# Earlier issue of expert 1's weight loads into the raw buffer slot shared with the routing phase

A Trainium2 kernel in raw Bass, reviewed for correctness before it was run.

## The reference

~~~python
import math
import jax, jax.numpy as jnp
from jax import lax
import numpy as np
D_MODEL = 1024
BATCH = 1
SEQ = 512
DEPTH = 1
N_MIXERS = 2
EPS = 1e-6
POOL_WINDOWS = (2, 4, 8, 16)
POOL_GROUPS = 4
POOL_GC = D_MODEL // POOL_GROUPS
MLSTM_HEADS = 8
MLSTM_DV = D_MODEL // MLSTM_HEADS
MLSTM_DQK = MLSTM_DV // 2
QK_W = MLSTM_HEADS * MLSTM_DQK
V_W = MLSTM_HEADS * MLSTM_DV
IN_W = 2 * QK_W + 2 * V_W + 2 * MLSTM_HEADS
CONV_K = 4
CHUNK = 64
N_GROUPS = 4
EXPERTS_PER_GROUP = 4
N_EXPERTS = N_GROUPS * EXPERTS_PER_GROUP
TOP_K = 2
D_FF_EXPERT = D_MODEL // 2
N_POOL = (DEPTH + N_MIXERS - 1) // N_MIXERS
N_MLSTM = DEPTH // N_MIXERS
kernel_name = "hybrid_pool_mlstm_hmoe"
def rmsnorm(x, g):
    xf = x.astype(jnp.float32)
    y = xf * lax.rsqrt(jnp.mean(xf * xf, axis=-1, keepdims=True) + EPS)
    return (y * g.astype(jnp.float32)).astype(x.dtype)
def pool_mixer(xn, w_pool, scale):
    B, S, D = xn.shape
    xf = xn.astype(jnp.float32)
    cs = jnp.pad(jnp.cumsum(xf, axis=1), ((0, 0), (1, 0), (0, 0)))
    t = jnp.arange(S, dtype=jnp.float32)
    outs = []
    for g, w in enumerate(POOL_WINDOWS):
        sl = slice(g * POOL_GC, (g + 1) * POOL_GC)
        c = cs[..., sl]
        upper = c[:, 1:]
        lower = jnp.pad(c[:, :S + 1 - w], ((0, 0), (w - 1, 0), (0, 0)))
        count = jnp.minimum(t + 1.0, float(w))
        outs.append((upper - lower) / count[None, :, None] - xf[..., sl])
    pooled = jnp.stack(outs, axis=2).astype(xn.dtype)
    y = jnp.einsum('bsgc,gcd->bsgd', pooled, w_pool).reshape(B, S, D)
    return y * scale
def causal_conv(x, w, b):
    C = x.shape[-1]
    y = lax.conv_general_dilated(x, w[:, None, :].astype(x.dtype), window_strides=(1,),
                                 padding=[(CONV_K - 1, 0)],
                                 dimension_numbers=('NWC', 'WIO', 'NWC'),
                                 feature_group_count=C)
    return y + b.astype(x.dtype)
def mlstm_chunkwise(q, k, v, li, lf):
    B, S, H, dk = q.shape
    dv = v.shape[-1]
    L = CHUNK
    NC = S // L
    def chunks4(a):
        return a.reshape(B, NC, L, H, a.shape[-1]).transpose(1, 0, 3, 2, 4)
    def chunks3(a):
        return a.reshape(B, NC, L, H).transpose(1, 0, 3, 2)
    mask = jnp.tril(jnp.ones((L, L), dtype=bool))
    def step(carry, xs):
        C, n, m = carry
        qc, kc, vc, lic, lfc = xs
        b = jnp.cumsum(lfc, axis=-1)
        dmat = jnp.where(mask, b[..., :, None] - b[..., None, :] + lic[..., None, :], -jnp.inf)
        inter = b + m[..., None]
        m_t = jnp.maximum(inter, jnp.max(dmat, axis=-1))
        scores = jnp.einsum('bhtd,bhsd->bhts', qc, kc) * jnp.exp(dmat - m_t[..., None])
        s_inter = jnp.exp(inter - m_t)
        num = (jnp.einsum('bhts,bhsv->bhtv', scores, vc)
               + s_inter[..., None] * jnp.einsum('bhvd,bhtd->bhtv', C, qc))
        den = jnp.sum(scores, axis=-1) + s_inter * jnp.einsum('bhd,bhtd->bht', n, qc)
        h = num / jnp.maximum(jnp.abs(den), jnp.exp(-m_t))[..., None]
        bL = b[..., -1]
        g = bL[..., None] - b + lic
        m_new = jnp.maximum(bL + m, jnp.max(g, axis=-1))
        w_s = jnp.exp(g - m_new[..., None])
        decay = jnp.exp(bL + m - m_new)
        C_new = decay[..., None, None] * C + jnp.einsum('bhs,bhsv,bhsd->bhvd', w_s, vc, kc)
        n_new = decay[..., None] * n + jnp.einsum('bhs,bhsd->bhd', w_s, kc)
        return (C_new, n_new, m_new), h
    init = (jnp.zeros((B, H, dv, dk), jnp.float32), jnp.zeros((B, H, dk), jnp.float32),
            jnp.zeros((B, H), jnp.float32))
    xs = (chunks4(q), chunks4(k), chunks4(v), chunks3(li), chunks3(lf))
    _, hs = lax.scan(step, init, xs)
    return hs.transpose(1, 0, 3, 2, 4).reshape(B, S, H, dv)
def mlstm_mixer(xn, w_in, conv_w, conv_b, b_i, b_f, head_norm, w_out):
    B, S, _ = xn.shape
    H = MLSTM_HEADS
    proj = xn @ w_in
    qk_pre, v, o_pre, gates = jnp.split(proj, [2 * QK_W, 2 * QK_W + V_W, 2 * QK_W + 2 * V_W], axis=-1)
    qk = jax.nn.silu(causal_conv(qk_pre, conv_w, conv_b))
    q = qk[..., :QK_W].reshape(B, S, H, MLSTM_DQK).astype(jnp.float32)
    k = qk[..., QK_W:].reshape(B, S, H, MLSTM_DQK).astype(jnp.float32) * (MLSTM_DQK ** -0.5)
    v = v.reshape(B, S, H, MLSTM_DV).astype(jnp.float32)
    gates = gates.astype(jnp.float32)
    li = gates[..., :H] + b_i.astype(jnp.float32)
    lf = jax.nn.log_sigmoid(gates[..., H:] + b_f.astype(jnp.float32))
    h = mlstm_chunkwise(q, k, v, li, lf)
    h = h * lax.rsqrt(jnp.mean(h * h, axis=-1, keepdims=True) + EPS)
    h = h.reshape(B, S, V_W) * head_norm.astype(jnp.float32)
    h = h * jax.nn.sigmoid(o_pre.astype(jnp.float32))
    return h.astype(xn.dtype) @ w_out
def hier_moe(xn, w_gr, b_gr, w_er, b_er, w_gate, w_up, w_down):
    B, S, D = xn.shape
    T = B * S
    xt = xn.reshape(T, D)
    gl = (xt @ w_gr).astype(jnp.float32) + b_gr.astype(jnp.float32)
    gp = jax.nn.softmax(gl, axis=-1)
    gsel = jnp.argmax(gl, axis=-1)
    pg = jnp.take_along_axis(gp, gsel[:, None], axis=-1)[:, 0]
    el = ((xt @ w_er).astype(jnp.float32) + b_er.astype(jnp.float32)).reshape(T, N_GROUPS, EXPERTS_PER_GROUP)
    el_sel = jnp.take_along_axis(el, gsel[:, None, None], axis=1)[:, 0]
    vals, idx = lax.top_k(el_sel, TOP_K)
    wk = jax.nn.softmax(vals, axis=-1) * pg[:, None]
    eid = gsel[:, None] * EXPERTS_PER_GROUP + idx
    comb = jnp.sum(jax.nn.one_hot(eid, N_EXPERTS, dtype=jnp.float32) * wk[..., None], axis=1)
    comb = comb.astype(xn.dtype)
    y = jnp.zeros((T, D), xn.dtype)
    for g in range(N_GROUPS):
        es = slice(g * EXPERTS_PER_GROUP, (g + 1) * EXPERTS_PER_GROUP)
        hg = jnp.einsum('td,edf->tef', xt, w_gate[es])
        hu = jnp.einsum('td,edf->tef', xt, w_up[es])
        act = jax.nn.silu(hg) * hu * comb[:, es, None]
        y = y + jnp.einsum('tef,efd->td', act, w_down[es])
    return y.reshape(B, S, D)
def setup_inputs(seed: int = 0) -> dict:
    key = jax.random.key(seed)
    ks = jax.random.split(key, 20)
    D = D_MODEL
    f32 = jnp.float32
    nrm = lambda k, shape, s: jax.random.normal(k, shape, f32) * s
    b_f = (jnp.tile(jnp.linspace(3.0, 6.0, MLSTM_HEADS, dtype=f32)[None], (N_MLSTM, 1))
           + nrm(ks[8], (N_MLSTM, MLSTM_HEADS), 0.1))
    return {
        "x": nrm(ks[0], (BATCH, SEQ, D), 1.0),
        "mix_norm": 1.0 + nrm(ks[1], (DEPTH, D), 0.02),
        "pool_w": nrm(ks[2], (N_POOL, POOL_GROUPS, POOL_GC, POOL_GC), POOL_GC ** -0.5),
        "pool_scale": 1.0 + nrm(ks[3], (N_POOL, D), 0.02),
        "w_in": nrm(ks[4], (N_MLSTM, D, IN_W), D ** -0.5),
        "conv_w": nrm(ks[5], (N_MLSTM, CONV_K, 2 * QK_W), CONV_K ** -0.5),
        "conv_b": nrm(ks[6], (N_MLSTM, 2 * QK_W), 0.01),
        "gate_bias_i": nrm(ks[7], (N_MLSTM, MLSTM_HEADS), 0.01),
        "gate_bias_f": b_f,
        "head_norm": 1.0 + nrm(ks[9], (N_MLSTM, V_W), 0.02),
        "w_out": nrm(ks[10], (N_MLSTM, V_W, D), V_W ** -0.5),
        "ffn_norm": 1.0 + nrm(ks[11], (DEPTH, D), 0.02),
        "w_group_router": nrm(ks[12], (DEPTH, D, N_GROUPS), D ** -0.5),
        "b_group_router": nrm(ks[13], (DEPTH, N_GROUPS), 0.01),
        "w_expert_router": nrm(ks[14], (DEPTH, D, N_EXPERTS), D ** -0.5),
        "b_expert_router": nrm(ks[15], (DEPTH, N_EXPERTS), 0.01),
        "w_gate": nrm(ks[16], (DEPTH, N_EXPERTS, D, D_FF_EXPERT), D ** -0.5),
        "w_up": nrm(ks[17], (DEPTH, N_EXPERTS, D, D_FF_EXPERT), D ** -0.5),
        "w_down": nrm(ks[18], (DEPTH, N_EXPERTS, D_FF_EXPERT, D), D_FF_EXPERT ** -0.5),
        "final_norm": 1.0 + nrm(ks[19], (D,), 0.02),
    }
def reference(x, mix_norm, pool_w, pool_scale, w_in, conv_w, conv_b, gate_bias_i, gate_bias_f,
              head_norm, w_out, ffn_norm, w_group_router, b_group_router, w_expert_router,
              b_expert_router, w_gate, w_up, w_down, final_norm):
    h = x
    for i in range(DEPTH):
        j = i // N_MIXERS
        hn = rmsnorm(h, mix_norm[i])
        if i % N_MIXERS == 0:
            h = h + pool_mixer(hn, pool_w[j], pool_scale[j])
        else:
            h = h + mlstm_mixer(hn, w_in[j], conv_w[j], conv_b[j], gate_bias_i[j], gate_bias_f[j],
                                head_norm[j], w_out[j])
        hn = rmsnorm(h, ffn_norm[i])
        h = h + hier_moe(hn, w_group_router[i], b_group_router[i], w_expert_router[i],
                         b_expert_router[i], w_gate[i], w_up[i], w_down[i])
    return rmsnorm(h, final_norm)
_drawn_inputs = setup_inputs
def setup_inputs(seed=0):
    import zlib
    import numpy as np
    out = dict(_drawn_inputs(seed))
    spreads = {}
    factors = {'b_group_router': 7.232,
     'b_expert_router': 19.464,
     'final_norm': 8.014,
     'pool_scale': 3.102,
     'ffn_norm': 3.166}
    for name, (base, spread) in spreads.items():
        noise = np.random.default_rng([zlib.crc32(name.encode()), seed]).standard_normal(out[name].shape)
        drawn = base * np.exp(spread * noise) if base else spread * noise
        out[name] = __import__('jax').numpy.asarray(drawn.astype(out[name].dtype))
    for name, factor in factors.items():
        out[name] = (out[name] * factor).astype(out[name].dtype)
    return out
~~~

## The kernel before

This version passed the check below.

Parts that the change does not touch are left out, as marked.

~~~python
from contextlib import ExitStack
import numpy as np
import concourse.bass as bass
from concourse import mybir
F32 = mybir.dt.float32
F32R = mybir.dt.float32r
F16 = mybir.dt.float16
I32 = mybir.dt.int32
ALU = mybir.AluOpType
ACT = mybir.ActivationFunctionType
AX = mybir.AxisListType
P = 128
EPS = 1e-6
WINDOWS = (2, 4, 8, 16)
TOP_K = 2
FAR = 1e30
FAR_ROW = 2048
BAND_NOW, BAND_PREV, BAND_FIRST, BANDS = 0, 4, 8, 12
IDENT, BEFORE, ONES, SLOT = 0, 1, 2, 3
VEC = 4 * P
DESC, TILE_NO, PAIR, TOKEN = VEC, VEC + 16, VEC + 24, VEC + 28
CONSTS = VEC + 32
def shape_constants(E, T):
    bands = np.zeros((P, BANDS, P), np.float32)
    s, t = np.arange(P)[:, None], np.arange(P)[None, :]
    for g, w in enumerate(WINDOWS):
        eye = (s == t).astype(np.float32)
        now = ((s <= t) & (s > t - w)).astype(np.float32)
        bands[:, BAND_NOW + g] = now / np.float32(w) - eye
        bands[:, BAND_PREV + g] = (s - P > t - w) / np.float32(w)
        bands[:, BAND_FIRST + g] = now / np.minimum(t + 1, w).astype(np.float32) - eye
    c = np.zeros((P, CONSTS), np.float32)
    for n, block in ((IDENT, s == t), (BEFORE, s < t), (ONES, s >= 0), (SLOT, t)):
        c[:, n * P:(n + 1) * P] = block
    c[:, DESC:DESC + E] = E - np.arange(E)
    c[:, TILE_NO:TILE_NO + 8] = np.arange(8)
    for i in range(T // P):
        c[:, PAIR + i] = TOP_K * (i * P + np.arange(P)) - FAR_ROW
        c[:, TOKEN + i] = i * P + np.arange(P) - FAR_ROW
    return bands.reshape(P, BANDS * P), c
def build(nc, x, x_t, router, pool_w, pool_scale, ffn_norm, w_gate, w_up, w_down, final_norm, bands, consts,
          out, G):
    T, D = x.shape
    E, _, F = w_gate.shape
    EPG = E // G
    NT, ND, NF = T // P, D // P, F // P
    GC = D // len(WINDOWS)
    CPG = GC // P
    HALF = D // 2
    NR = G + E
    W = ND * F
    CHUNKS = 4
    C = W // CHUNKS
    BUFS = 4
    STEP = 3 * CHUNKS
    OV = TOP_K * T // P - 1
    assert E % 2 == 0 and NF * D == W and HALF == 512 and F == 512 and CPG == 2 and C == 2 * F == D
    SPARE_BANK = 2
    DVE_HOTS = 6
    STEP0_HOTS = 12
    assert TOP_K * T <= FAR_ROW // 2 and BUFS == CHUNKS
    rows_dram = nc.dram_tensor("normed_rows", (T, D), F32, kind="Internal").ap()
    parts = nc.dram_tensor("expert_parts", (TOP_K * T, D), F32, kind="Internal").ap()
    with ExitStack() as ctx:
        def sb(name, shape, dt=F32):
            return ctx.enter_context(nc.sbuf_tensor(name, shape, dt))
        def sem(name):
            return ctx.enter_context(nc.semaphore(name))
        bank = [ctx.enter_context(nc.psum_tensor(f"bank{i}", [P, 512], F32)) for i in range(8)]
        raw = sb("raw", [P, 2, 3, W])
        w_hi = sb("w_hi", [P, BUFS, C], F32R)
        w_lo = sb("w_lo", [P, BUFS, C], F32R)
        h = sb("h", [P, NT, D])
        gx = sb("gx", [P, 2, D])
        x_hi = sb("x_hi", [P, ND, P], F32R)
        x_lo = sb("x_lo", [P, ND, P], F32R)
        sil = sb("sil", [P, F])
        act = sb("act", [P, F])
        act_hi = sb("act_hi", [P, NF, P], F32R)
        act_lo = sb("act_lo", [P, NF, P], F32R)
        yrow = sb("yrow", [P, 2, D])
        cst = sb("cst", [P, CONSTS])
        count_by = sb("count_by", [P, 2, P], F16)
        small = sb("small", [P, 2 * ND + NR + ND * NR])
        ss = sb("ss", [P, 3, NT])
        table_in = sb("table_in", [P, 1])
        table_out = sb("table_out", [P, 3])
        ms, inv, root, newton, rstd = (sb(n, [P, 3, NT]) for n in ("ms", "inv", "root", "newton", "rstd"))
        L = sb("L", [P, NT, NR])
        gtmp = sb("gtmp", [P, 4, NT, G])
        gcol = sb("gcol", [P, 10, NT])
        em = sb("em", [P, 2, NT, E])
        etmp = sb("etmp", [P, 2, NT, E])
        oh = sb("oh", [P, TOP_K, NT, E])
        mask = sb("mask", [P, NT + 1, E], F16)
        pos = sb("pos", [P, 2, NT, E])
        value = sb("value", [P, NT, E, 2], F16)
        onehot = sb("onehot", [P, E, NT, P], F16)
        slots = sb("slots", [P, E, 2], I32)
        oslots = sb("oslots", [P, 2], I32)
        wk = sb("wk", [P, TOP_K, NT])
        w_last = sb("w_last", [P, TOP_K, NT])
        weighted = sb("weighted", [P, NT, P])
        weighted_T = sb("weighted_T", [P, NT, P])
        second_weights = weighted
        cnt = sb("cnt", [P, 4, E])
        cmax = sb("cmax", [P, 2])
        over = sb("over", [P, 1], I32)
        ovc = sb("ovc", [P, 3, OV, E])
        ovf = sb("ovf", [P, 4, 8])
        opos = sb("opos", [P, 3, NT, OV])
        ovalue = sb("ovalue", [P, NT, OV, 2], F16)
        expert_no = sb("expert_no", [P, 8], I32)
        xT = raw[:, 1, 0, :].rearrange("p (i j t) -> p i j t", i=NT, j=ND)
        wp = raw[:, 1, 1, 0:ND * GC].rearrange("p (j d) -> p j d", j=ND)
        pscale = raw[:, 1, 1, ND * GC:ND * GC + D]
        rows = raw[:, 1, 2, :].rearrange("p (i d) -> p i d", i=NT)
        ffnb = yrow[:, 0, :]
        band_raw = raw[:, 0, 2, 0:BANDS * P].rearrange("p (n t) -> p n t", n=BANDS)
        hT = xT
        z_hi, z_lo = w_hi, w_lo
        band_now_prev, band_first, band_first_lo = x_hi, x_lo[:, 0:4], x_lo[:, 4:8]
        oxT = raw[:, 1, 0, 0:D].rearrange("p (j t) -> p j t", j=ND)
        oactT = raw[:, 1, 0, D:D + F].rearrange("p (j t) -> p j t", j=NF)
        fnorm = raw[:, 0, 2, 0:D]
        part = raw[:, 0, 0:2, :].rearrange("p a (b k d) -> p (a b) k d", b=2, k=TOP_K)
        mixn, ffnn = small[:, 0:ND], small[:, ND:2 * ND]
        bias = small[:, 2 * ND:2 * ND + NR]
        wr = small[:, 2 * ND + NR:].rearrange("p (j n) -> p j n", j=ND)
        def block_of(n):
            return cst[:, n * P:(n + 1) * P]
        ident = block_of(IDENT)
        x_loaded = [sem(f"x_loaded{i}") for i in range(NT)]
        xT_loaded = [sem(f"xT_loaded{i}") for i in range(NT)]
        bands_loaded = sem("bands_loaded")
        pscale_loaded = sem("pscale_loaded")
        ffnb_loaded = sem("ffnb_loaded")
        consts_loaded = sem("consts_loaded")
        pool_w_loaded = [sem(f"pool_w_loaded{a}") for a in range(2)]
        small_loaded = sem("small_loaded")
        fnorm_loaded = sem("fnorm_loaded")
        w_loaded = [[[sem(f"w{m}_loaded{s}_{a}") for a in range(2)] for m in "gud"] for s in range(2)]
        squared = sem("squared")
        dve = sem("dve")
        inv_ready = sem("inv_ready")
        root_ready = sem("root_ready")
        rstd_ready = sem("rstd_ready")
        wp_ready = sem("wp_ready")
        wr_ready = sem("wr_ready")
        count_by_ready = sem("count_by_ready")
        z_psum = sem("z_psum")
        z_hi_ready = sem("z_hi_ready")
        z_lo_ready = sem("z_lo_ready")
        band_hi_ready = sem("band_hi_ready")
        band_lo_ready = sem("band_lo_ready")
        mix_done = sem("mix_done")
        h_ready = sem("h_ready")
        hT_psum = sem("hT_psum")
        hT_ready = sem("hT_ready")
        r_ready = sem("r_ready")
        rows_stored = sem("rows_stored")
        logits_done = sem("logits_done")
        diff_ready = sem("diff_ready")
        exp_ready = sem("exp_ready")
        mask_ready = sem("mask_ready")
        pos_done = sem("pos_done")
        onehot_ready = sem("onehot_ready")
        slot_psum = sem("slot_psum")
        slots_ready = sem("slots_ready")
        over_ready = sem("over_ready")
        pool_onehot_ready = sem("pool_onehot_ready")
        table_in_cleared = sem("table_in_cleared")
        gx_cleared = sem("gx_cleared")
        gx_loaded = [sem(f"gx_loaded{s}") for s in range(2)]
        yrow_free = sem("yrow_free")
        hi_ready = sem("hi_ready")
        lo_ready = sem("lo_ready")
        used = sem("used")
        xT_psum = sem("xT_psum")
        x_hi_ready = sem("x_hi_ready")
        x_lo_ready = sem("x_lo_ready")
        sil_ready = sem("sil_ready")
        act_ready = sem("act_ready")
        actT_psum = sem("actT_psum")
        act_hi_ready = sem("act_hi_ready")
        act_lo_ready = sem("act_lo_ready")
        y_ready = sem("y_ready")
        y_stored = sem("y_stored")
        o_plan = sem("o_plan")
        o_dve_plan = sem("o_dve_plan")
        o_w_loaded = sem("o_w_loaded")
        o_slots_ready = sem("o_slots_ready")
        o_gx_loaded = sem("o_gx_loaded")
        o_pe = sem("o_pe")
        o_act = sem("o_act")
        o_dve = sem("o_dve")
        o_stored = sem("o_stored")
        weighted_ready = sem("weighted_ready")
        weighted_psum = sem("weighted_psum")
        weighted_T_ready = sem("weighted_T_ready")
        zeros_ready = sem("zeros_ready")
        zeros_stored = sem("zeros_stored")
        part_loaded = [sem(f"part_loaded{i}") for i in range(NT)]
        second_weights_ready = sem("second_weights_ready")
        last_psum = sem("last_psum")
        sum_ready = sem("sum_ready")
        pool_steps = sem("pool_steps")
        last_rstd_ready = sem("last_rstd_ready")
        out_ready = sem("out_ready")
        out_stored = sem("out_stored")
        block = ctx.enter_context(nc.Block())
        def chunks_before(e):
            return e * STEP - CHUNKS
        GATE, UP, DOWN = range(3)
        def weights(e, m):
            return (w_gate, w_up, w_down)[m][e].rearrange("(j p) n -> p j n", p=P)
        def raw_at(s, m):
            return raw[:, s, m, :].rearrange("p (j n) -> p j n", j=(ND, ND, NF)[m])
        def raw_chunk(s, m, c):
            return raw[:, s, m, c * C:(c + 1) * C]
        def halves(t):
            return [t[:, 4 * b:4 * b + 4, :] for b in range(2)]
        def bank4(n):
            return bank[n][:, :].rearrange("p (j t) -> p j t", j=4)
        def newton_step(eng, chain, turn, n, cols):
            eng.wait_ge(root_ready, turn)
            chain(eng.tensor_tensor(newton[:, n, cols], root[:, n, cols], root[:, n, cols], ALU.mult))
            chain(eng.tensor_tensor(newton[:, n, cols], newton[:, n, cols], ms[:, n, cols], ALU.mult))
            chain(eng.tensor_scalar(newton[:, n, cols], newton[:, n, cols], -0.5, 1.5, ALU.mult, ALU.add))
            return eng.tensor_tensor(rstd[:, n, cols], newton[:, n, cols], root[:, n, cols], ALU.mult)
        @block.sync
        def _(sp):
            def load_pool_w(a):
                half = slice(a * (ND // 2), (a + 1) * (ND // 2))
                sp.dma_start(wp[:, half, :], pool_w[2 * a:2 * a + 2].rearrange("g (c p) d -> p (g c) d", p=P))\
                    .then_inc(pool_w_loaded[a], 16)
            def load_xT(i):
                sp.dma_start(xT[:, i], x_t[:, i]).then_inc(xT_loaded[i], 16)
            load_pool_w(0)
            load_xT(0)
            load_pool_w(1)
            load_xT(1)
            load_xT(2)
            sp.dma_start(raw[:, 0, 2, 0:BANDS * P], bands).then_inc(bands_loaded, 16)
            load_xT(3)
            sp.dma_start(ffnb, ffn_norm.partition_broadcast(P)).then_inc(ffnb_loaded, 16)
            def load(e, s, m, a):
                k = (ND, ND, NF)[m] // 2
                sp.dma_start(raw_at(s, m)[:, a * k:(a + 1) * k], weights(e, m)[:, a * k:(a + 1) * k])\
                    .then_inc(w_loaded[s][m][a], 16)
            def load_both(e, s, m):
                load(e, s, m, 0)
                load(e, s, m, 1)
            load_both(0, 0, GATE)
            load_both(0, 0, UP)
            sp.wait_ge(band_hi_ready, 1)
            sp.wait_ge(band_lo_ready, 1)
            load_both(0, 0, DOWN)
            sp.wait_ge(rows_stored, 16 * NT)
            load_both(1, 1, UP)
            sp.wait_ge(gx_loaded[0], 16)
            load_both(1, 1, GATE)
            load_both(1, 1, DOWN)
            def reload(e, s, m, chunks, third_before):
                for a in range(2):
                    sp.wait_ge(lo_ready, chunks + 2 * a + 2)
                    sp.wait_ge(*third_before[a])
                    load(e, s, m, a)
            reload(2, 0, GATE, 0, ((w_loaded[1][GATE][1], 16), (w_loaded[1][DOWN][0], 16)))
            reload(2, 0, UP, CHUNKS, ((w_loaded[1][DOWN][1], 16), (w_loaded[0][GATE][0], 32)))
            def reload_step(e, s, turn, turn_before, turn_two_before):
                n = e * STEP - (2 * STEP + CHUNKS)
                same, other = w_loaded[s], w_loaded[1 - s]
                reload(e, s, GATE, n, ((other[UP][1], turn_before), (same[DOWN][0], turn_two_before)))
                reload(e, s, UP, n + CHUNKS, ((same[DOWN][1], turn_two_before), (same[GATE][0], turn)))
                reload(e - 1, 1 - s, DOWN, n + 2 * CHUNKS, ((same[GATE][1], turn), (same[UP][0], turn)))
            with sp.Fori(1, E // 2 - 1) as it:
                turns = [sp.to_reg(it * 16 + 16 * n) for n in range(3)]
                reload_step(it * 2 + 1, 1, turns[1], turns[1], turns[0])
                reload_step(it * 2 + 2, 0, turns[2], turns[1], turns[1])
            reload(E - 2, 0, DOWN, chunks_before(E - 3) + 2 * CHUNKS,
                   ((w_loaded[0][UP][1], 8 * E), (w_loaded[1][DOWN][0], 8 * E - 16)))
            reload(E - 1, 1, GATE, chunks_before(E - 3),
                   ((w_loaded[1][DOWN][1], 8 * E - 16), (w_loaded[0][DOWN][0], 8 * E)))
            reload(E - 1, 1, UP, chunks_before(E - 3) + CHUNKS,
                   ((w_loaded[0][DOWN][1], 8 * E), (w_loaded[1][GATE][0], 8 * E)))
            reload(E - 1, 1, DOWN, chunks_before(E - 2) + 2 * CHUNKS,
                   ((w_loaded[1][GATE][1], 8 * E), (w_loaded[1][UP][0], 8 * E)))
            sp.wait_ge(over_ready, 1)
            n_over = sp.value_load(over[0:1, 0:1], min_val=0, max_val=T)
            with sp.If(n_over > 0):
                sp.wait_ge(o_plan, 1)
                for j in range(OV):
                    e = sp.value_load(expert_no[0:1, j:j + 1], min_val=0, max_val=E - 1)
                    if j:
                        sp.wait_ge(o_pe, 5 * j)
                    for m in range(3):
                        sp.dma_start(raw_at(0, m), weights(e, m)).then_inc(o_w_loaded, 16)
                sp.wait_ge(o_stored, 16 * OV)
            sp.nop()
            sp.wait_ge(lo_ready, chunks_before(E - 1) + CHUNKS)
            sp.dma_start(fnorm, final_norm.partition_broadcast(P)).then_inc(fnorm_loaded, 16)
            sp.wait_ge(zeros_stored, 16)
            sp.wait_ge(y_stored, 16 * (E - 1))
            for i in range(NT):
                sp.dma_start(part[:, i], parts[i * TOP_K * P:(i + 1) * TOP_K * P, :]
                             .rearrange("(p k) d -> p k d", k=TOP_K)).then_inc(part_loaded[i], 16)
            for i in range(NT):
                sp.wait_ge(out_ready, i + 1)
                sp.dma_start(out[i * P:(i + 1) * P, :], h[:, i, :]).then_inc(out_stored, 16)
            sp.wait_ge(out_stored, 16 * NT)
        @block.gpsimd
        def _(pool):
            pool.dma_start(small[:, :], router).then_inc(small_loaded, 16)
            pool.memset(table_in[:, :], 0.0).then_inc(table_in_cleared, 1)
            pool.memset(gx[:, :, :], 0.0).then_inc(gx_cleared, 1)
            pool.memset(yrow[:, 1, :], 0.0).then_inc(zeros_ready, 1)
            pool.dma_start(cst[:, :], consts).then_inc(consts_loaded, 16)
            for i in range(NT):
                pool.wait_ge(r_ready, i + 1)
                pool.dma_start(rows_dram[i * P:(i + 1) * P, :], rows[:, i, :]).then_inc(rows_stored, 16)
            pool.sem_inc(yrow_free, 1)
            pool.wait_ge(rows_stored, 16 * NT)
            pool.wait_ge(gx_cleared, 1)
            def gather(index, parity, done):
                return pool.indirect_dma_start(gx[:, parity, :], None, rows_dram, bass.IndirectOffsetOnAxis(index, 0),
                                               bounds_check=T - 1, oob_is_err=False).then_inc(done, 16)
            def scatter(index, parity, done):
                pool.indirect_dma_start(parts, bass.IndirectOffsetOnAxis(index, 0), yrow[:, parity, :], None,
                                        bounds_check=TOP_K * T - 1, oob_is_err=False).then_inc(done, 16)
            def store_results(e):
                pool.wait_ge(y_ready, 2 * e + 2)
                scatter(slots[:, e, 0:1], e % 2, y_stored)
            pool.wait_ge(slots_ready, 1)
            gather(slots[:, 0, 1:2], 0, gx_loaded[0])
            def one_hots(experts):
                for e in experts:
                    for i in range(NT):
                        ins = pool.tensor_scalar(onehot[:, e, i, :], block_of(SLOT), pos[:, 1, i, e:e + 1],
                                                 None, ALU.is_equal)
                    ins.then_inc(pool_onehot_ready, 1)
            one_hots(range(DVE_HOTS, DVE_HOTS + 1))
            pool.wait_ge(slots_ready, 2)
            gather(slots[:, 1, 1:2], 1, gx_loaded[1])
            one_hots(range(DVE_HOTS + 1, DVE_HOTS + 3))
            pool.wait_ge(xT_psum, 2)
            gather(slots[:, 2, 1:2], 0, gx_loaded[0])
            one_hots(range(DVE_HOTS + 3, E))
            for e in range(E):
                if e < E - 3:
                    pool.wait_ge(xT_psum, 2 * (e + 2))
                    gather(slots[:, e + 3, 1:2], (e + 3) % 2, gx_loaded[(e + 3) % 2])
                if e == 1:
                    pool.wait_ge(slots_ready, 3)
                    pool.wait_ge(zeros_ready, 1)
                    scatter(slots[:, E - 1, 0:1], 1, zeros_stored)
                if e == 2:
                    pool.wait_ge(zeros_stored, 16)
                    pool.sem_inc(yrow_free, 1)
                if e >= 2:
                    pool.wait_ge(y_stored, 16 * (e - 1))
                    pool.sem_inc(yrow_free, 1)
                if e:
                    store_results(e - 1)
            pool.wait_ge(y_stored, 16 * (E - 1))
            pool.sem_inc(yrow_free, 1)
            pool.wait_ge(over_ready, 1)
            n_over = pool.value_load(over[0:1, 0:1], min_val=0, max_val=T)
            with pool.If(n_over > 0):
                for j in range(OV):
                    pool.wait_ge(o_slots_ready, j + 1)
                    gather(oslots[:, 1:2], 0, o_gx_loaded)
                    pool.wait_ge(o_act, 4 * j + 4)
                    scatter(oslots[:, 0:1], 0, o_stored)
            pool.nop()
            def chain(ins):
                ins.then_inc(pool_steps, 1)
                steps[0] += 1
                pool.wait_ge(pool_steps, steps[0])
            steps = [0]
            for i in range(NT):
                pool.wait_ge(inv_ready, 5 + i)
                newton_step(pool, chain, 5 + i, 2, slice(i, i + 1)).then_inc(last_rstd_ready, 1)
        @block.scalar
        def _(actv):
            actv.dma_start(pscale, pool_scale.partition_broadcast(P)).then_inc(pscale_loaded, 16)
            for i in range(NT):
                actv.dma_start(h[:, i, :], x[i * P:(i + 1) * P, :]).then_inc(x_loaded[i], 16)
            def load_table(turn, function):
                actv.activation(table_out[:, turn:turn + 1], table_in[:, :], function)
            actv.wait_ge(table_in_cleared, 1)
            load_table(0, ACT.Sqrt)
            actv.wait_ge(gx_cleared, 1)
            def square(n, i):
                if n + i:
                    actv.wait_ge(squared, n * NT + i)
                actv.activation(gx[:, 0, :], h[:, i, :], ACT.Square, accum_out=ss[:, n, i:i + 1]).then_inc(squared, 1)
            def square_root(turn, n, cols):
                actv.wait_ge(inv_ready, turn)
                actv.activation(root[:, n, cols], inv[:, n, cols], ACT.Sqrt).then_inc(root_ready, 1)
            def norm_z(i):
                actv.wait_ge(z_psum, i + 1)
                for b in range(2):
                    cols = slice(b * HALF, (b + 1) * HALF)
                    actv.activation(z_hi[:, i, cols], bank[2 * i + b][:, :], ACT.Copy,
                                    scale=rstd[:, 0, i:i + 1]).then_inc(z_hi_ready, 1)
            def copy_hT(i):
                for b in range(2):
                    actv.wait_ge(hT_psum, 2 * i + b + 1)
                    actv.activation(hT[:, i, 4 * b:4 * b + 4, :], bank4(4 + b), ACT.Copy).then_inc(hT_ready, 1)
            def square_h(i):
                actv.wait_ge(h_ready, i + 1)
                square(1, i)
            def square_x(i):
                actv.wait_ge(x_loaded[i], 16)
                square(0, i)
            square_x(0)
            square_x(1)
            square_root(1, 0, slice(0, 2))
            square_x(2)
            actv.wait_ge(rstd_ready, 1)
            norm_z(0)
            square_x(3)
            square_root(2, 0, slice(2, 4))
            norm_z(1)
            actv.wait_ge(bands_loaded, 16)
            actv.activation(band_now_prev[:, :, :], band_raw[:, BAND_NOW:BAND_FIRST], ACT.Copy)
            actv.activation(band_first, band_raw[:, BAND_FIRST:BANDS], ACT.Copy).then_inc(band_hi_ready, 1)
            actv.wait_ge(rstd_ready, 2)
            norm_z(2)
            norm_z(3)
            actv.wait_ge(consts_loaded, 16)
            actv.activation(count_by[:, :, :], cst[:, BEFORE * P:(ONES + 1) * P].rearrange("p (n t) -> p n t", n=2),
                            ACT.Copy).then_inc(count_by_ready, 1)
            square_h(0)
            copy_hT(0)
            square_h(1)
            square_root(3, 1, slice(0, 2))
            copy_hT(1)
            square_h(2)
            copy_hT(2)
            square_h(3)
            square_root(4, 1, slice(2, 4))
            copy_hT(3)
            actv.wait_ge(diff_ready, 1)
            actv.activation(gtmp[:, 1], gtmp[:, 0], ACT.Exp).then_inc(exp_ready, 1)
            actv.wait_ge(diff_ready, 2)
            actv.activation(gcol[:, 7], gcol[:, 6], ACT.Exp).then_inc(exp_ready, 1)
            load_table(1, ACT.Silu)
            actv.wait_ge(logits_done, 1)
            def round_chunks(m, s, turn, first_chunk, wait=True, chunks=range(CHUNKS)):
                for c in chunks:
                    if c % 2 == 0:
                        actv.wait_ge(w_loaded[s][m][c // 2], turn)
                    if wait:
                        actv.wait_ge(used, first_chunk + (c + 1 - BUFS))
                    actv.activation(w_hi[:, c, :], raw_chunk(s, m, c), ACT.Copy).then_inc(hi_ready, 1)
            def rows_high(e):
                for b, dst in enumerate(halves(x_hi)):
                    actv.wait_ge(xT_psum, e * 2 + (b + 1))
                    actv.activation(dst, bank4(2 + b), ACT.Copy).then_inc(x_hi_ready, 1)
            def act_high(e):
                actv.wait_ge(actT_psum, e + 1)
                actv.activation(act_hi[:, :, :], bank4(4), ACT.Copy).then_inc(act_hi_ready, 1)
            def results(e, parity, first_bank=5):
                actv.wait_ge(yrow_free, e + 1)
                for b in range(2):
                    actv.activation(yrow[:, parity, b * HALF:(b + 1) * HALF], bank[first_bank + b][:, :], ACT.Copy)\
                        .then_inc(y_ready, 1)
            def step(e, s, turn, turn_before, first=False, second=False):
                n = 0 if first else chunks_before(e)
                round_chunks(GATE, s, turn, n, wait=not first)
                if not first:
                    if not second:
                        results(e - 2, s)
                    act_high(e - 1)
                round_chunks(UP, s, turn, n + CHUNKS)
                if not first:
                    actv.wait_ge(act_ready, e)
                actv.activation(sil[:, :], bank[0][:, :], ACT.Silu).then_inc(sil_ready, 1)
                if not first:
                    round_chunks(DOWN, 1 - s, turn_before, n + 2 * CHUNKS)
                rows_high(e + 1)
            actv.wait_ge(weighted_psum, 1)
            actv.activation(weighted_T[:, :, :], bank4(4), ACT.Copy).then_inc(weighted_T_ready, 1)
            rows_high(0)
            step(0, 0, 16, None, first=True)
            step(1, 1, 16, 16, second=True)
            with actv.Fori(1, E // 2 - 1) as it:
                step(it * 2, 0, it * 16 + 16, it * 16)
                step(it * 2 + 1, 1, it * 16 + 16, it * 16 + 16)
            step(E - 2, 0, 8 * E, 8 * E - 16)
            n = chunks_before(E - 1)
            round_chunks(DOWN, 0, 8 * E, n, chunks=range(CHUNKS // 2))
            act_high(E - 2)
            results(E - 3, 1)
            round_chunks(DOWN, 0, 8 * E, n, chunks=range(CHUNKS // 2, CHUNKS))
            round_chunks(GATE, 1, 8 * E, n + CHUNKS)
            results(E - 2, 0, SPARE_BANK)
            round_chunks(UP, 1, 8 * E, n + 2 * CHUNKS)
            actv.wait_ge(act_ready, E - 1)
            actv.activation(sil[:, :], bank[0][:, :], ACT.Silu).then_inc(sil_ready, 1)
            act_high(E - 1)
            round_chunks(DOWN, 1, 8 * E, chunks_before(E))
            actv.wait_ge(used, chunks_before(E) + CHUNKS)
            results(E - 1, 1)
            actv.wait_ge(over_ready, 1)
            n_over = actv.value_load(over[0:1, 0:1], min_val=0, max_val=T)
            with actv.If(n_over > 0):
                actv.wait_ge(yrow_free, E + 1)
                with actv.Fori(0, OV) as j:
                    actv.wait_ge(o_pe, j * 5 + 3)
                    actv.activation(sil[:, :], bank[0][:, :], ACT.Silu).then_inc(o_act, 1)
                    actv.wait_ge(o_pe, j * 5 + 4)
                    actv.activation(oactT, bank4(4), ACT.Copy).then_inc(o_act, 1)
                    actv.wait_ge(o_pe, j * 5 + 5)
                    for b in range(2):
                        actv.activation(yrow[:, 0, b * HALF:(b + 1) * HALF], bank[5 + b][:, :], ACT.Copy)\
                            .then_inc(o_act, 1)
            actv.nop()
            load_table(2, ACT.Sqrt)
            for i in range(NT):
                actv.wait_ge(sum_ready, i + 1)
                square(2, i)
                square_root(5 + i, 2, slice(i, i + 1))
        @block.vector
        def _(v):
            steps = {"dve": 0, "o_dve_plan": 0}
            def chain(ins, own="dve"):
                done = dve if own == "dve" else o_dve_plan
                steps[own] += 1
                ins.then_inc(done, 1)
                v.wait_ge(done, steps[own])
            def inverse_mean(n, cols):
                v.wait_ge(squared, n * NT + cols.stop)
                chain(v.tensor_scalar(ms[:, n, cols], ss[:, n, cols], 1.0 / D, EPS, ALU.mult, ALU.add))
# ... lines 537 to 563 left out
            def norm_rows(i):
                v.scalar_tensor_tensor(rows[:, i, :], h[:, i, :], rstd[:, 1, i:i + 1], ffnb, ALU.mult, ALU.mult)\
                    .then_inc(r_ready, 1)
            rsqrt_mean( 1, 0, slice(0, 2)).then_inc(rstd_ready, 1)
            v.wait_ge(rstd_ready, 1)
# ... lines 569 to 588 left out
            norm_rows(3)
            v.wait_ge(logits_done, 1)
            chain(v.tensor_tensor(L[:, :, :], bank[6][:, 0:NT * NR].rearrange("p (i n) -> p i n", i=NT),
                                  rstd[:, 1, :].unsqueeze(2).to_broadcast([P, NT, NR]), ALU.mult))
# ... lines 593 to 667 left out
            def step(e, s, first=False, second=False):
                n = 0 if first else chunks_before(e)
                rests_of_chunks(GATE, s, n)
                if not first:
                    act_low(e - 1)
                rests_of_chunks(UP, s, n + CHUNKS)
                if not first:
                    rests_of_chunks(DOWN, 1 - s, n + 2 * CHUNKS, range(CHUNKS - 1))
# ... lines 676 to 694 left out
            rests_of_chunks(DOWN, 0, n, range(CHUNKS // 2, CHUNKS))
            rests_of_chunks(GATE, 1, n + CHUNKS)
            rests_of_chunks(UP, 1, n + 2 * CHUNKS)
            for i in range(NT):
                ins = v.tensor_scalar(second_weights[:, i, :], ident, wk[:, 1, i:i + 1], None, ALU.mult)
# ... lines 700 to 787 left out
        def _(pe):
# ... lines 789 to 847 left out
            logits(2)
            logits(3).then_inc(logits_done, 1)
            pe.wait_ge(mask_ready, 1)
            pe.wait_ge(count_by_ready, 1)
# ... lines 852 to 894 left out
            def step(e, s, loads, first=False, more_slots=()):
                n = 0 if first else chunks_before(e)
                pe.wait_ge(x_hi_ready, e * 2 + 2)
                pe.wait_ge(x_lo_ready, e * 2 + 2)
                up_or_gate(GATE, n)
                up_or_gate(UP, n + CHUNKS)
                pe.wait_ge(gx_loaded[1 - s], loads)
                rows_transposed(1 - s, xT_psum)
                for k in more_slots:
# ... lines 904 to 914 left out
            last.then_inc(weighted_psum, 1)
            pe.wait_ge(gx_loaded[0], 16)
            rows_transposed(0, xT_psum)
            step(0, 0, 16, first=True, more_slots=range(DVE_HOTS, STEP0_HOTS))
# ... lines 919 to 928 left out
            down(n, SPARE_BANK)
            up_or_gate(GATE, n + CHUNKS)
            up_or_gate(UP, n + 2 * CHUNKS)
            pe.wait_ge(act_ready, E)
            act_transposed().then_inc(actT_psum, 1)
# ... lines 934 to 939 left out
            with pe.If(n_over > 0):
                pe.wait_ge(o_plan, 1)
                for j in range(OV):
# ... lines 943 to 947 left out
                    pe.wait_ge(o_w_loaded, 48 * j + 48)
                    for m in (GATE, UP):
                        for k in range(ND):
                            last = pe.matmul(bank[m][:, :], oxT[:, k, :], raw_at(0, m)[:, k, :],
# ... lines 952 to 983 left out
def kernel(**inputs):
# ... lines 985 to 990 left out
    T, D = x.shape
    w_group, w_expert = of("w_group_router"), of("w_expert_router")
    G, E = w_group.shape[1], w_expert.shape[1]
# ... lines 994 to 1008 left out
    for name, a in arrays.items():
        maps[f"in_{name}"] = a
        aps.append(nc.dram_tensor(f"in_{name}", a.shape, mybir.dt.from_np(a.dtype), kind="ExternalInput").ap())
    aps.append(nc.dram_tensor("out", x.shape, F32, kind="ExternalOutput").ap())
# ... lines 1013 to 1016 left out
~~~

## The change

The change fills slot 1 of `raw` sooner, so that expert 1's weights arrive while routing still runs. Each load is held until the temporaries sharing its memory are finished: UP after the pooling weights and scale, GATE after the transposed rows, DOWN after the stored normed rows. A new `gathering` semaphore lets the first token gather be issued ahead of the second GATE half, without waiting for that gather to land. The order of the loads is unchanged.

~~~diff
--- before.py
+++ after.py
@@ -170,8 +170,9 @@
         over_ready = sem("over_ready")
         pool_onehot_ready = sem("pool_onehot_ready")
         table_in_cleared = sem("table_in_cleared")
         gx_cleared = sem("gx_cleared")
+        gathering = sem("gathering")
         gx_loaded = [sem(f"gx_loaded{s}") for s in range(2)]
         yrow_free = sem("yrow_free")
         hi_ready = sem("hi_ready")
         lo_ready = sem("lo_ready")
@@ -255,12 +256,16 @@
             load_both(0, 0, UP)
             sp.wait_ge(band_hi_ready, 1)
             sp.wait_ge(band_lo_ready, 1)
             load_both(0, 0, DOWN)
+            sp.wait_ge(r_ready, NT - 1)
+            load_both(1, 1, UP)
+            sp.wait_ge(logits_done, 1)
+            sp.wait_ge(rows_stored, 16 * (NT - 1))
+            load(1, 1, GATE, 0)
+            sp.wait_ge(gathering, 1)
+            load(1, 1, GATE, 1)
             sp.wait_ge(rows_stored, 16 * NT)
-            load_both(1, 1, UP)
-            sp.wait_ge(gx_loaded[0], 16)
-            load_both(1, 1, GATE)
             load_both(1, 1, DOWN)
             def reload(e, s, m, chunks, third_before):
                 for a in range(2):
                     sp.wait_ge(lo_ready, chunks + 2 * a + 2)
@@ -332,8 +337,9 @@
                 pool.wait_ge(y_ready, 2 * e + 2)
                 scatter(slots[:, e, 0:1], e % 2, y_stored)
             pool.wait_ge(slots_ready, 1)
             gather(slots[:, 0, 1:2], 0, gx_loaded[0])
+            pool.sem_inc(gathering, 1)
             def one_hots(experts):
                 for e in experts:
                     for i in range(NT):
                         ins = pool.tensor_scalar(onehot[:, e, i, :], block_of(SLOT), pos[:, 1, i, e:e + 1],
~~~

## The check

The check is the build for the chip, then a run in the instruction-level simulator with its race detector on. The run must end, and the outputs must be finite and agree with the reference within bounds. The ways it can end:

A. it passes
B. a data race: two accesses to the same memory (SBUF, PSUM or DRAM) that nothing orders, a PSUM bank conflict among them
C. a semaphore race: a wait that different increments can meet, or an increment or clear that is not ordered with a wait and can change what the wait sees
D. deadlock or hang: instructions wait on each other for ever, whether the build finds the cycle, the simulator stops, or the run times out
E. NaN or inf turns up in an output or on the way
F. wrong values: finite, but they differ from the reference by more than the check allows
G. a read of memory that was never written or still holds another tile's data, or an access out of bounds
H. the build refuses the kernel: no space, an operand or instruction that the hardware rules do not allow, or a check of the builder such as low-precision accumulation
I. the chip stops the program with an error

## The review, before the run

**UP load against `wp` and `pscale`.** `raw[:, 1, 1]` holds both, and the load now waits for `r_ready` >= 3 where it used to wait for all four row stores.
- `norm_rows(2)` reads `rstd[:, 1, 2]`. That column comes from `square_root(4, 1, slice(2, 4))`, which ACT runs after `square_h(3)`.
- `square_h(3)` waits for `h_ready` >= 4, so all four tiles of `h` exist before the third `r_ready`.
- The DVE reads of `pscale` are therefore finished. So are the PE reads of `wp`, through `z_psum`, `z_hi_ready` and `mix_done`.
- Three is enough although the fourth `norm_rows` may still run, because that one touches `h`, `ffnb` and `rows`, none of which is in this region.

**GATE load against `xT`/`hT`.** `raw[:, 1, 0]` is 4096 columns.
- Half 0 covers 2048 columns, which is tiles 0 and 1 of `hT`; half 1 covers tiles 2 and 3.
- `logits(3).then_inc(logits_done, 1)` is last in PE order, and PE completes matmuls in order, so every logits read has ended.
- ACT's writes of `hT` precede those reads.
- `oxT` and `oactT` reuse this memory only in the overflow branch, much later.

**DOWN load against `rows`.** It still waits for `rows_stored` >= 64, the sum of all four stores. The `gather` on the pool queue also keeps its wait for 64.

**`gathering`.** There is one `pool.sem_inc(gathering, 1)` and one wait for 1. It follows `slots_ready` >= 1, which needs none of the delayed weights, so no cycle appears. It does not claim that the gather has landed, and the GATE load does not touch `gx`. PE still waits on `gx_loaded[0]`.

**Load order and counts.** The order remains UP 0/1, GATE 0/1, DOWN 0/1. Each `w_loaded[1][m][a]` still receives 16, so the `third_before` waits and later turns are unchanged.

**`rows_stored` at 48, the place that deserves the least trust.** The new line is `sp.wait_ge(rows_stored, 16 * (NT - 1))`.
- The pool loop issues four stores, each `.then_inc(rows_stored, 16)`. Between them it waits only on `r_ready`, never on an earlier store.
- The fourth store is issued once `r_ready` reaches 4, and nothing makes it wait for SP to pass 48. All four stores can be in flight together.
- A DMA's 16 is made of separate per-engine increments. A total of 48 can be three whole stores, or for example 16 + 16 + 8 + 8 with two unfinished.
- The Trainium skill's page "DMA: Bandwidth & Descriptors" says that completion is not FIFO per issuing engine. It warns of exactly this fill-up when DMAs in flight share a semaphore.
- The wait is therefore one that different sets of increments can meet. The old code used this semaphore only at 64, which has a single meaning.

The rest of the kernel avoids the pattern. `x_loaded`, `xT_loaded`, `pool_w_loaded`, `part_loaded` and `w_loaded` each give every DMA its own semaphore. For `y_stored`, the pool queue waits for `16 * (e - 1)` before it issues the next scatter, so those intermediate values are unambiguous. `out_stored` is waited on only in total.

No data depends on the 48: GATE half 0 is protected by `logits_done`, and DOWN by 64. Wrong values or a data race are therefore unlikely. The question is whether the race detector objects to the ambiguous wait itself, or treats stores from one queue as ordered.

**Other points.** There is no arithmetic, shape or dtype change, one extra semaphore, no new memory and no new PSUM access.

Chances: A 0.31, B 0.05, C 0.59, D 0.02, E 0.005, F 0.01, G 0.005, H 0.005, I 0.005.

Forecast: C.

## The result

The version failed with a semaphore race.

~~~text
SemaphoreRace: SP (I-73) waits for semaphore $146 rows_stored >= 48, which can be met by Pool (I-382) (incremented it to 16), Pool (I-384) (incremented it to 32), Pool (I-386) (incremented it to 48) and also by Pool (I-384) (incremented it to 32), Pool (I-386) (incremented it to 48), Pool (I-388) (incremented it to 64): on hardware the wait may pass after either.
~~~

## The repair

A later version passed the same check. Against the failing version:

~~~diff
--- before.py
+++ after.py
@@ -165,18 +165,19 @@
         mask_ready = sem("mask_ready")
         pos_done = sem("pos_done")
         onehot_ready = sem("onehot_ready")
         slot_psum = sem("slot_psum")
         slots_ready = sem("slots_ready")
         over_ready = sem("over_ready")
         pool_onehot_ready = sem("pool_onehot_ready")
         table_in_cleared = sem("table_in_cleared")
         gx_cleared = sem("gx_cleared")
+        storing = sem("storing")
         gathering = sem("gathering")
         gx_loaded = [sem(f"gx_loaded{s}") for s in range(2)]
         yrow_free = sem("yrow_free")
         hi_ready = sem("hi_ready")
         lo_ready = sem("lo_ready")
         used = sem("used")
         xT_psum = sem("xT_psum")
         x_hi_ready = sem("x_hi_ready")
         x_lo_ready = sem("x_lo_ready")
@@ -254,19 +255,19 @@
                 load(e, s, m, 1)
             load_both(0, 0, GATE)
             load_both(0, 0, UP)
             sp.wait_ge(band_hi_ready, 1)
             sp.wait_ge(band_lo_ready, 1)
             load_both(0, 0, DOWN)
             sp.wait_ge(r_ready, NT - 1)
             load_both(1, 1, UP)
             sp.wait_ge(logits_done, 1)
-            sp.wait_ge(rows_stored, 16 * (NT - 1))
+            sp.wait_ge(storing, 1)
             load(1, 1, GATE, 0)
             sp.wait_ge(gathering, 1)
             load(1, 1, GATE, 1)
             sp.wait_ge(rows_stored, 16 * NT)
             load_both(1, 1, DOWN)
             def reload(e, s, m, chunks, third_before):
                 for a in range(2):
                     sp.wait_ge(lo_ready, chunks + 2 * a + 2)
                     sp.wait_ge(*third_before[a])
@@ -318,18 +319,19 @@
         def _(pool):
             pool.dma_start(small[:, :], router).then_inc(small_loaded, 16)
             pool.memset(table_in[:, :], 0.0).then_inc(table_in_cleared, 1)
             pool.memset(gx[:, :, :], 0.0).then_inc(gx_cleared, 1)
             pool.memset(yrow[:, 1, :], 0.0).then_inc(zeros_ready, 1)
             pool.dma_start(cst[:, :], consts).then_inc(consts_loaded, 16)
             for i in range(NT):
                 pool.wait_ge(r_ready, i + 1)
                 pool.dma_start(rows_dram[i * P:(i + 1) * P, :], rows[:, i, :]).then_inc(rows_stored, 16)
+            pool.sem_inc(storing, 1)
             pool.sem_inc(yrow_free, 1)
             pool.wait_ge(rows_stored, 16 * NT)
             pool.wait_ge(gx_cleared, 1)
             def gather(index, parity, done):
                 return pool.indirect_dma_start(gx[:, parity, :], None, rows_dram, bass.IndirectOffsetOnAxis(index, 0),
                                                bounds_check=T - 1, oob_is_err=False).then_inc(done, 16)
             def scatter(index, parity, done):
                 pool.indirect_dma_start(parts, bass.IndirectOffsetOnAxis(index, 0), yrow[:, parity, :], None,
                                         bounds_check=TOP_K * T - 1, oob_is_err=False).then_inc(done, 16)
~~~

## Which parts matter

Each of these was run through the same check:

- only the part of the repair at lines 174 to 174 (from `gathering = sem("gathering")`) of the failing version: failed with a semaphore race, as before
- the repair without its part at lines 263 to 263 (from `sp.wait_ge(rows_stored, 16 * (NT - 1))`) of the failing version: failed with a semaphore race, as before
- the repair without its part at lines 327 to 327 (from `pool.sem_inc(yrow_free, 1)`) of the failing version: deadlocked ("DeadlockException: Deadlock detected! / simulate(): machine quiescent with 52 timeline(s) still parked — deadlock: /   core 0 I-1403: parked on SemWait { wait: SyncWait { sync_type: semaphore, id: 164, ant_name: Some("hi_ready"), wait_mode: sem_ge_imm, wait_value: Some(9), wait_reg: None }, receive_overhead_ns: 7 }")

## Why

**The fault.** The change adds `sp.wait_ge(rows_stored, 16 * (NT - 1))`, which is a wait for 48 with NT = 4. `rows_stored` is raised only by the pool loop, whose four stores each end in `.then_inc(rows_stored, 16)`. Inside that loop the only wait is `pool.wait_ge(r_ready, i + 1)`. It orders a store after the rows it reads, not after the store before it.

The fourth store therefore needs `r_ready` >= 4 and nothing from SP's new wait. All four stores can be in flight while SP waits for 48.

**The message by arithmetic.** Four trips give four increments, and the message names four pool instructions reaching 16, 32, 48 and 64. They are trips 0 to 3: I-382, I-384, I-386 and I-388.
- Trips 0, 1 and 2 sum to 48.
- Trips 1, 2 and 3 also sum to 48, with trip 0 not yet landed.

The checker names both sets: it does not take stores issued from one queue to land in order. The version before waited on this semaphore only for `16 * NT` = 64. All four increments are needed for that, so only one set can meet it.

**The repair.** `storing` is raised once, by `pool.sem_inc(storing, 1)` after the store loop, and SP waits for 1 in place of the 48. One increment can meet that wait.

Its meaning also changes. It says that the pool queue has gone past issuing all four stores, not that any has landed. No data needed the stronger claim, as far as the printed lines show:
- GATE half 0 lies in `raw[:, 1, 0]`, which `sp.wait_ge(logits_done, 1)` guards.
- `rows` lies in `raw[:, 1, 2]`, which only DOWN loads overwrite, the first of them after the unchanged `sp.wait_ge(rows_stored, 16 * NT)`.

The repair therefore removes the ambiguous wait itself. By the printed lines, the replacement serves only to pace the load.

**What the part runs decide.**
- The declaration `storing = sem("storing")` alone changes nothing: same race.
- Without the swapped wait the race stays, so the swap is needed to remove it.
- Without `pool.sem_inc(storing, 1)` the run deadlocks, so the swap needs its increment.

**That deadlock in code order.** SP's `sp.wait_ge(storing, 1)` stands before `load(1, 1, GATE, 0)`. On ACT, `step(0, …, first=True)` raises `hi_ready` eight times (GATE and UP, four chunks each). Then `step(1, …)` begins with `round_chunks(GATE, …)`, which waits on `w_loaded[1][GATE][0]` before the ninth increment.

SP never passes, the load is never issued, and ACT never gives the ninth. The parked wait for `hi_ready` 9 is a consequence. Which engine owns I-1403 is not shown.

**Unrelated lines.** `gathering`, the `r_ready` and `logits_done` waits and the load order stay unchanged in the passing version.

**Not settled.** Deleting the wait for 48 outright, or giving each store its own semaphore, might also pass; neither was run.

## On a chip

The ambiguity is real on a chip: the Trainium skill's page "DMA: Bandwidth & Descriptors" says a DMA runs on up to 16 engines that finish independently, and that DMAs in flight on one semaphore can fill a count before an earlier one has landed. In this kernel an early pass would only start the first GATE half sooner, since by the printed code `logits_done` guards that memory and the total of 64 guards `rows`, so wrong results are not shown. No chip run is shown.

## The review in hindsight

The review forecast C and named the exact line. The deciding step was reading the pool loop for what it does not wait on: "Between them it waits only on `r_ready`, never on an earlier store." It then compared 48, a partial sum, with 64, which needs all four stores.

It left open whether the detector "treats stores from one queue as ordered". The message answers that it does not. Its example of 16 + 16 + 8 + 8 uses partial per-engine counts, which is how a DMA's increments arrive on a chip; the tool's two sets are made of whole stores.

One statement is loose. `w_loaded` does not "give every DMA its own semaphore": later experts' loads reuse it with rising turns. Those waits are unambiguous for another reason, because `reload` waits on `lo_ready` before issuing again.

Its finding that no data depends on the 48 agrees with the repair, which replaces it with a mere issue marker.

## What to carry to other kernels

When a change adds a wait on a semaphore that several DMAs raise, list every DMA that can be in flight at that point and ask whether a different set reaches the same count. A wait for the total has one meaning. A wait for part of it has one meaning only if the DMAs beyond that part are held until the ones it counts have landed. If the wait is only for pacing, a separate semaphore raised once by the issuing engine after the issue can stand in for it; it does not say that the data has landed, so check that other waits protect the data and that the increment is really there.
